# A change to a kernel

A Trainium2 kernel in raw Bass. Each change is traced through the code before it is run; then its result is given, and at the end why.

## The inputs

From the reference program:

~~~python
D_MODEL = 1024
BATCH = 1
SEQ = 256
DEPTH = 2
HEAD_DIM = 64
N_MIXERS = 2
DSW_GROUPS = ((128, 1), (512, 4), (2048, 16))
DSW_N_GROUPS = len(DSW_GROUPS)
DSW_HEADS_PER_GROUP = D_MODEL // (2 * HEAD_DIM)
DSW_HEADS = DSW_N_GROUPS * DSW_HEADS_PER_GROUP
DSW_OUT_WIDTH = DSW_HEADS_PER_GROUP * HEAD_DIM
MOBA_HEADS = D_MODEL // HEAD_DIM
MOBA_BLOCK = 256
MOBA_TOPK = 3
MOBA_Q_CHUNK = 32
D_FF = 4 * D_MODEL
REL_BUCKETS = 32
REL_MAX_DISTANCE = 2048
BIAS_HEADS = max(DSW_HEADS, MOBA_HEADS)
N_A_LAYERS = (DEPTH + 1) // 2
N_B_LAYERS = DEPTH // 2
EPS = 1e-6
NEG = -1e30
SCALE = HEAD_DIM ** -0.5
N_META = 16
N_Q_HEADS = 8
N_KV_HEADS = 2
GROUP = N_Q_HEADS // N_KV_HEADS
ATTN_WIDTH = N_Q_HEADS * HEAD_DIM
KV_WIDTH = N_KV_HEADS * HEAD_DIM
WINDOW = 128
BLOCK = 128
CONV_CH = D_MODEL // 2
CONV_WIDTH = 31
N_BUCKETS = 32
MAX_DISTANCE = 128
D_FF_2 = 2816
N_EXPERTS = 8
TOP_K = 2
D_EXPERT = 1408
N_DENSE = (DEPTH + 1) // 2
N_MOE = DEPTH // 2
ALPHA = (2 * DEPTH) ** 0.25
def setup_inputs(seed=0):
    out = dict(first_inputs(seed))
    for name, value in second_inputs(seed + 1).items():
        if name != "x":
            out[name + "_2"] = value
    return out
def setup_inputs(seed=0):
    import zlib
    import numpy as np
    out = dict(_drawn_inputs(seed))
    spreads = {}
    factors = {'norm_mix': 3.956,
     'a_q_gain': 8.0,
     'a_k_gain': 8.0,
     'b_q_gain': 8.0,
     'b_k_gain': 8.0,
     'conv_b_2': 4.421,
     'conv_ln_g_2': 6.049,
     'conv_ln_b_2': 8.0,
     'sinks_2': 8.0,
     'rel_bias_2': 2.677}
    for name, (base, spread) in spreads.items():
        noise = np.random.default_rng([zlib.crc32(name.encode()), seed]).standard_normal(out[name].shape)
        drawn = base * np.exp(spread * noise) if base else spread * noise
        out[name] = __import__('jax').numpy.asarray(drawn.astype(out[name].dtype))
    for name, factor in factors.items():
        out[name] = (out[name] * factor).astype(out[name].dtype)
    return out
~~~

## The kernel

This version passes the check below. Parts that the changes do not touch are left out, as marked.

~~~python
import math
from contextlib import ExitStack
import numpy as np
import concourse.bass as bass
from concourse import mybir
F32 = mybir.dt.float32
F32R = mybir.dt.float32r
I32 = mybir.dt.int32
ALU = mybir.AluOpType
ACT = mybir.ActivationFunctionType
AX = mybir.AxisListType.X
P = 128
D = 1024
KD = D // P
S = 256
# ... lines 16 to 78 left out
    def of(self, sem, key=0):
        return self.handle(sem), self.value.get((sem, key), 0) if self.dry else self.value[sem, key]
# ... lines 81 to 98 left out
class Wait:
    def __init__(self, eng):
        self.eng, self.seen = eng, {}
    def wait_ge(self, sem, value):
        if value > self.seen.get(sem.name, 0):
            self.eng.wait_ge(sem, value)
            self.seen[sem.name] = value
# ... lines 106 to 137 left out
def model_kernel(nc, w_d, x_d, meta_d, small_d, const_d, look_d, tab1_d, tab2_d, out_d):
    bias_d = nc.dram_tensor("bias_scratch", (56, JB), F32, kind="Internal").ap()
    ctx = ExitStack()
    with ctx:
# ... lines 142 to 152 left out
        RES = sb("res", [P, KD, T])
# ... lines 154 to 325 left out
        def tensor_program(w, pe):
# ... lines 327 to 888 left out
                    for tt in range(2):
                        pe.transpose(PS[b][:, tt * P:(tt + 1) * P], mine[:, tt, :].bitcast(F32), ident)
                    for tt in range(2):
                        ins = pe.matmul(PS[b][:, 256:257], mine[:, tt, :].bitcast(F32), cm[:, tt, x:x + 1], start=tt == 0, stop=tt == 1)
                    ins.then_inc(*m.inc("group_sp", ("select", x)))
                def scatter(x, js):
                    k = x % 2
                    for j in js:
                        b, old = bank(("scatter", x, j), ("added", (x, j)))
                        vacant(old)
                        w.wait_ge(*m.of("expert_low", (x, j // 2)))
                        for i in range(2):
                            o = k * 1024 + (2 * j + i) * P
                            pe.matmul(PS[b][:, i * S:(i + 1) * S], OH[:, o:o + P], SX[k][:, :], start=True, stop=False)
                            ins = pe.matmul(PS[b][:, i * S:(i + 1) * S], OL[:, o:o + P], SX[k][:, :], start=False, stop=True)
                        ins.then_inc(*m.inc("group_sp", ("scatter", x, j)))
                for x in range(8):
                    k, j = x % 2, x // 2
                    mine = slice(k * P, (k + 1) * P)
                    def between(gi, late):
                        if x == 0 and (gi, late) == (0, 0):
                            select(0)
                        if x > 0 and gi == 0:
                            scatter(x - 1, (2, 3) if late else (0, 1))
                        if x < 7 and (gi, late) == (1, 0):
                            select(x + 1)
                        if x < 6 and (gi, late) in ((1, 1), (2, 0)):
                            gather(j + 1, k * 2 + gi - 1, "group_sp")
                    def operand(kt):
                        w.wait_ge(*m.of("gathered_high", (j, kt)))
                        w.wait_ge(*m.of("gathered_low", (j, kt)))
                    turn = gate_up("sp", x, 1, lambda kt, i: GH[j % 2][:, kt, mine], lambda kt, i: GL[j % 2][:, kt, mine], operand, None,
                                   between)
                    down("sp", x, 1, lambda kt, i: SHH[k][:, kt, :], lambda kt, i: SHL[k][:, kt, :],
                         lambda g, kt: turn() if (g, kt) == (1, 0) else None, lambda g, i: [("expert_out", (x, g))])
                scatter(7, range(4))
            def every_token():
                def operand(kt):
                    w.wait_ge(*m.of("again_high", kt))
                    w.wait_ge(*m.of("again_low", kt))
                for x in range(8):
                    k = x % 2
                    turn = gate_up("et", x, 2, xh_t, xl_t, operand, None, lambda gi, late: None)
                    turn()
                    down("et", x, 2, lambda kt, i: EHH[k][:, kt, i * P:(i + 1) * P], lambda kt, i: EHL[k][:, kt, i * P:(i + 1) * P],
                         lambda g, kt: None, lambda g, i: [("summed", (x, g, i))])
                for tt in range(2):
                    for g in range(2):
                        b, old = bank(("back", tt, g), ("back_added", (tt, g)))
                        vacant(old)
                        w.wait_ge(*m.of("summed", (7, g, tt)))
                        for c in range(4):
                            ins = pe.transpose(PS[b][:, c * P:(c + 1) * P], ACC[:, tt, (g * 4 + c) * P:(g * 4 + c + 1) * P], ident)
                        ins.then_inc(*m.inc("group_et", ("back", tt, g)))
            def last_norm(tag, sem, keys):
                b, old = bank((tag, "last_mean"))
                vacant(old)
                for kt in range(KD):
                    w.wait_ge(*m.of(sem, keys[kt // 2]))
                    ins = pe.matmul(PS[b][:, 0:S], ones, RES[:, kt, M:T], start=kt == 0, stop=kt == KD - 1)
                ins.then_inc(*m.inc("last_sum", "mean"))
                b, old = bank((tag, "last_var"))
                vacant(old)
                for kt in range(KD):
                    w.wait_ge(*m.of("last_sq", kt // 2))
                    ins = pe.matmul(PS[b][:, 0:S], ones, SQ[:, kt, M:T], start=kt == 0, stop=kt == KD - 1)
                ins.then_inc(*m.inc("last_sum", "var"))
            warm_up(5)
            mixer(0)
            ffn_block(0)
            mixer(1)
            ffn_block(1)
            last_sums("f1", "mean_e")
            mix_layer(0, "mean_e")
            dense()
            mix_layer(1, "n2")
            route()
# ... lines 966 to 972 stand in the diff
            with w.eng.Else():
                every_token()
                m.other_arm("last_sum")
                last_norm("et", "back_added", [(1, 1)] * 4)
        class Splits:
            def __init__(self, split):
                self.at, self.made, self.split, self.held = 0, 0, split, False
            def enter(self, u):
                while self.made < min(u + NW, N_UNITS) and not self.held:
                    self.split(self.made)
                    self.made += 1
            def hold(self):
                self.held = True
            def go_on(self):
                self.held = False
                self.enter((self.at - 1) // UT)
            def one_ahead(self):
                self.split(self.made)
                self.made += 1
            def take(self, n):
                if self.at % UT == 0:
                    self.enter(self.at // UT)
                self.at += n
            def run(self, n):
                self.take(n)
                if self.at // UT > (self.at - n) // UT and self.at < N_UNITS * UT:
                    self.enter(self.at // UT)
        def unit_event(u):
            return "group", ("unit", u)
        def scalar_program(w, act):
            arm = ["group"]
            def first_half():
                w.wait_ge(*m.of("first_in"))
                act.activation(WH[0][:, 0:HALF], stg[0][:, 0:HALF], ACT.Copy).then_inc(*m.inc("first_high", 0))
            def second_half():
                w.wait_ge(*m.of("w_in0", 0))
                act.activation(WH[0][:, HALF:], stg[0][:, HALF:], ACT.Copy).then_inc(*m.inc("w_high", 0))
                sp.made = 1
            def split(u):
                w.wait_ge(*m.of(f"w_in{u % NS}", u))
                if u >= NW:
                    w.wait_ge(*m.of("group" if u - NW < MOE_UNIT else arm[0], ("unit", u - NW)))
                act.activation(WH[u % NW][:, :], stg[u % NS][:, :], ACT.Copy).then_inc(*m.inc("w_high", u))
            sp = Splits(split)
            def walk(NT, KT, evac=None):
                for nt in range(NT):
                    for kt in range(KT):
                        sp.take(1)
                    if evac is not None:
                        evac(nt)
            def walk_late(NT, KT, evac):
                for nt in range(NT):
                    sp.at += KT
                    evac(nt)
                    sp.enter((sp.at - 1) // UT)
            def bank(key):
                return PS[m.bank.get(key, 0)]
            def rms_high(gname, l, kt, st):
                high = XF[:, kt, 0, :] if gname == "nffn" else XH[:, kt, M:T]
                act.activation(high, RES[:, kt, M:T], ACT.Copy, scale=small(gname, l * 8 + kt)).then_inc(*m.inc("x_high", (st, kt)))
            def turn_pair(tag, a, i, j):
                n = len(j["chunks"])
                for g in range(0, n, 4):
                    nc = min(4, n - g)
                    w.wait_ge(*m.of("group", ("turn", tag, i, g)))
                    if i >= 3:
                        w.wait_ge(*m.of("group", ("pair", tag, (i - 3) // 2 * 2 + 1)))
                    act.activation(a["PT"][i % 3][:, g:g + nc, :].rearrange("p a b -> p (a b)"),
                                   bank(("turn", tag, i, g))[:, 0:nc * P], ACT.Copy).then_inc(*m.inc("turned_p", (tag, i, g)))
            def mixer(l):
                c, a, jobs = MIXER[l], mix1[l], JOBS1[l]
                plan, rest = PLAN1[l]
                D, st, n = c["deep"], f"m{l}", len(JOBS1[l])
                rst = st6[:, 1, 0:2]
                def step(i):
                    if D <= i < n + D:
                        turn_pair(st, a, i - D, jobs[i - D])
# ... lines 1050 to 1297 left out
            def residual(kts, scale, bias):
                for kt in kts:
                    w.wait_ge(*m.of("resid_y", kt))
                    act.activation(RES[:, kt, M:T], YT[kt % 4], ACT.Identity, bias=bias(kt), scale=scale).then_inc(*m.inc("resid", kt))
# ... lines 1302 to 1314 left out
                        act.activation(XTH[:, tt, sl], ZT[:, tt, sl], ACT.Copy).then_inc(*m.inc("xt_high", (tt, q)))
                    if q == 0:
                        w.wait_ge(*m.of("top_gap"))
                        act.activation(s1[:, :, 3:4], s1[:, :, 4:5], ACT.Exp).then_inc(*m.inc("top_exp", 0))
                for kt in range(0, KD, 2):
                    take_out(0, kt, "group")
                    gathered_high(0, kt)
                    gathered_high(0, kt + 1)
            def gate_up(tag, x, nT, HH, between, prev):
                pend = []
                def turn():
                    while pend:
                        gi, n0, nn, i = pend.pop(0)
                        w.wait_ge(*m.of(f"group_{tag}", ("ht", x, gi, i)))
                        if x >= 2:
                            w.wait_ge(*m.of(f"group_{tag}", ("down", x - 2, 1, nT - 1)))
                        act.activation(HH[:, n0:n0 + nn, i * P:(i + 1) * P],
                                       bank((tag, "ht", x, gi, i))[:, 0:nn * P].rearrange("p (a b) -> p a b", a=nn),
                                       ACT.Copy).then_inc(*m.inc(f"h_high_{tag}", (x, gi, i)))
                for gi, (n0, nn) in enumerate(GU):
                    for up in range(2):
                        for kt in range(KD):
                            sp.run(nn)
                        if up == 0:
                            turn()
                            between(gi, 0)
                    for i in range(nT):
                        j = i if nT == 2 else gi % 2
                        w.wait_ge(*m.of(f"group_{tag}", ("gu", x, gi, 0, i)))
                        if j in prev:
                            w.wait_ge(*m.of(f"hidden_{tag}", prev[j]))
                        act.activation(mtmp[j][:, 0:nn * P], bank((tag, "gu", x, gi, 0, i))[:, 0:nn * P],
                                       ACT.Silu).then_inc(*m.inc(f"gate_{tag}", (x, gi, i)))
                        prev[j] = (x, gi, i)
                        pend.append((gi, n0, nn, i))
                    between(gi, 1)
                return turn
            def sparse():
                prev = {}
                def select(x):
                    k, b = x % 2, bank(("select", x))
                    w.wait_ge(*m.of("group_sp", ("select", x)))
                    if x >= 2:
                        w.wait_ge(*m.of("group_sp", ("scatter", x - 2, 3)))
                    act.activation(SX[k][:, :], b[:, 0:256], ACT.Copy).then_inc(*m.inc("slots_copied", x))
                    act.activation(CO[:, k:k + 1], b[:, 256:257], ACT.Copy).then_inc(*m.inc("slots_out", x))
                for x in range(8):
                    k = x % 2
                    def between(gi, late):
                        if x == 0 and (gi, late) == (0, 0):
                            select(0)
                        if x == 0 and gi < 2:
                            residual(range(4 * gi + 2 * late, 4 * gi + 2 * late + 2), ALPHA, lambda kt: AB[:, kt:kt + 1])
                        if x < 7 and (gi, late) == (1, 0):
                            select(x + 1)
                        if x < 6 and (gi, late) in ((1, 1), (2, 0)):
                            gather(x // 2 + 1, k * 2 + gi - 1)
                    turn = gate_up("sp", x, 1, SHH[k], between, prev)
                    for g, kt in DOWN:
                        if (g, kt) == (1, 0):
                            turn()
                        sp.take(4)
                        if kt < 10:
                            continue
                        w.wait_ge(*m.of("group_sp", ("down", x, g, 0)))
                        w.wait_ge(*m.of("slots_out", x))
                        if x >= 1:
                            w.wait_ge(*m.of("expert_low", (x - 1, g)))
                        act.activation(OF[:, g * 512:(g + 1) * 512], bank(("sp", "down", x, g, 0))[:, :], ACT.Copy,
                                       scale=CO[:, k:k + 1]).then_inc(*m.inc("expert_out", (x, g)))
                        w.wait_ge(*m.last("expert_out"))
                        if x >= 2:
                            w.wait_ge(*m.of("group_sp", ("scatter", x - 2, 3)))
                        act.activation(OH[:, k * 1024 + g * 512:k * 1024 + (g + 1) * 512], OF[:, g * 512:(g + 1) * 512],
                                       ACT.Copy).then_inc(*m.inc("expert_high", (x, g)))
            def every_token():
                prev = {}
                w.wait_ge(*m.of("chosen", 1))
                residual(range(KD), 1.0, lambda kt: small("ln1b", KD + kt))
                for kt in range(KD):
                    act.activation(XH[:, kt, :], RES[:, kt, :], ACT.Copy).then_inc(*m.inc("again_high", kt))
                for x in range(8):
                    turn = gate_up("et", x, 2, EHH[x % 2], lambda gi, late: None, prev)
                    turn()
                    for _ in DOWN:
                        sp.take(4)
            w.wait_ge(*m.of("seed"))
            act.activation(st6[:, 5, 62:63], st6[:, 5, 61:62], ACT.Copy).then_inc(*m.step("table"))
            w.wait_ge(*m.of("small_in"))
            mixer(0)
            ffn_block(0)
            mixer(1)
            ffn_block(1)
            split_norm("mean_e", "embb", 0)
            mix_layer(0)
            split_norm("n10", "ln1b", 0)
            dense()
            split_norm("n2", "ln2b", 0)
            mix_layer(1)
            route()
# ... lines 1415 to 1421 stand in the diff
            sp.at, sp.made, w.seen = state[0], state[1], dict(state[2])
            m.count["w_high"] = sp.made
            with w.eng.Else():
                arm[0] = "group_et"
                m.other_arm("resid")
                every_token()
                m.other_arm("last_sq", "last_guess", "last_out")
                last_norm()
        def vector_program(w, vec):
            def first_half():
                w.wait_ge(*m.of("first_high"))
                vec.tensor_tensor(WL[0][:, 0:HALF], stg[0][:, 0:HALF], WH[0][:, 0:HALF].bitcast(F32),
                                  ALU.subtract).then_inc(*m.inc("first_low", 0))
            def second_half():
                w.wait_ge(*m.of("w_high", 0))
                vec.tensor_tensor(WL[0][:, HALF:], stg[0][:, HALF:], WH[0][:, HALF:].bitcast(F32),
                                  ALU.subtract).then_inc(*m.inc("w_low_v", 0))
                sp.made = 1
            def split(u):
                w.wait_ge(*m.of("w_high", u))
                n = VW if u >= MOE_UNIT else UT * P
                vec.tensor_tensor(WL[u % NW][:, 0:n], stg[u % NS][:, 0:n], WH[u % NW][:, 0:n].bitcast(F32),
                                  ALU.subtract).then_inc(*m.inc("w_low_v", u))
            sp = Splits(split)
            def walk(NT, KT, evac=None):
                for nt in range(NT):
                    for kt in range(KT):
                        sp.take(1)
                    if evac is not None:
                        evac(nt)
            def walk_late(NT, KT, evac):
                for nt in range(NT):
                    sp.at += KT
                    evac(nt)
                    sp.enter((sp.at - 1) // UT)
            def bank(key):
                return PS[m.bank.get(key, 0)]
            def rsqrt(a, r, tmp, sem, key):
                vec.tensor_scalar(tmp.bitcast(I32), a.bitcast(I32), 1, None, ALU.logical_shift_right).then_inc(*m.step("v_step"))
                w.wait_ge(*m.last("v_step"))
                vec.tensor_scalar(r.bitcast(I32), tmp.bitcast(I32), -1.0, MAGIC, ALU.mult, ALU.add).then_inc(*m.step("v_step"))
                for n in range(3):
                    w.wait_ge(*m.last("v_step"))
                    vec.tensor_tensor(tmp, r, r, ALU.mult).then_inc(*m.step("v_step"))
                    w.wait_ge(*m.last("v_step"))
                    vec.scalar_tensor_tensor(tmp, tmp, -0.5, a, ALU.mult, ALU.mult).then_inc(*m.step("v_step"))
                    w.wait_ge(*m.last("v_step"))
                    ins = vec.scalar_tensor_tensor(r, tmp, 1.5, r, ALU.add, ALU.mult)
                    if n < 2:
                        ins.then_inc(*m.step("v_step"))
                ins.then_inc(*m.inc(sem, key))
            def token_stats(name, tiles, dst, scale, eps):
                for i, (c, n) in enumerate(tiles):
                    w.wait_ge(*m.of("group", (name, "sum", i)))
                    vec.tensor_scalar(dst[0:n, i:i + 1], bank((name, "sum", i))[0:n, 0:1], scale, eps, ALU.mult,
                                      ALU.add).then_inc(*m.inc("stat", (name, i)))
                w.wait_ge(*m.last("stat"))
            def rms_low(gname, l, kt, st):
                w.wait_ge(*m.of("x_high", (st, kt)))
                high, low = (XF[:, kt, 0, :], XF[:, kt, 1, :]) if gname == "nffn" else (XH[:, kt, M:T], XL[:, kt, M:T])
                vec.scalar_tensor_tensor(low, RES[:, kt, M:T], small(gname, l * 8 + kt), high.bitcast(F32), ALU.mult,
                                         ALU.subtract).then_inc(*m.inc("x_low", (st, kt)))
            def mixer(l):
                c, a, jobs = MIXER[l], mix1[l], JOBS1[l]
                plan, rest = PLAN1[l]
                D, st, n = c["deep"], f"m{l}", len(JOBS1[l])
                ssq, rr, rtmp = st6[:, 3, :], st6[:, 4, :], st6[:, 5, :]
                def step(i):
                    if i < n:
                        j = jobs[i]
                        nk, bias, L, z = j["nk"], j["add"], a["L"][i % D], a["z"][:, i % (D + 2), :]
                        nm = z[:, 0:1]
                        nb = bias.shape[1]
                        wd = nk // nb
                        w.wait_ge(*m.of(f"bias_in{l}", 2 if l == 0 else 0))
                        so_far = HUGE
                        for s0 in range(0, nb, 512 // wd):
                            s1 = min(nb, s0 + 512 // wd)
# ... lines 1500 to 1576 left out
                    vec.tensor_tensor(RES[:, nt, M:T], RES[:, nt, M:T], bank((f"wo{l}", nt))[:, 0:S], ALU.add).then_inc(*m.inc("res", (st, nt)))
# ... lines 1578 to 1615 left out
                    vec.tensor_tensor(RES[:, nt, M:T], RES[:, nt, M:T], XC[:, nt, M:T], ALU.add).then_inc(*m.inc("res", (st, nt)))
# ... lines 1617 to 1862 left out
            def take_out(j, kt, sem):
                q = kt // 4 * 2 + 1
                w.wait_ge(*m.of(sem, ("gather", j, q)))
                if j == 1:
                    w.wait_ge(*m.of("resid", KD - 1))
# ... lines 1868 to 1884 left out
            def residual(kts):
                for kt in kts:
                    y = YT[kt % 4]
                    if kt >= 4:
                        w.wait_ge(*m.of("resid", kt - 4))
# ... lines 1890 to 2013 left out
            def sparse():
                prev = {}
                def scatter(x, js):
                    for j in js:
# ... lines 2018 to 2021 left out
                        else:
                            w.wait_ge(*m.of("resid", 2 * j + 1))
                        vec.tensor_tensor(r, r, bank(("scatter", x, j))[:, :].rearrange("p (a b) -> p a b", a=2),
                                          ALU.add).then_inc(*m.inc("added", (x, j)))
                gates("sp")
                w.wait_ge(*m.of("mean", "n11"))
                for x in range(8):
                    k = x % 2
                    def between(gi, late):
                        if x == 0 and gi < 2:
                            residual(range(4 * gi + 2 * late, 4 * gi + 2 * late + 2))
                        if x > 0 and gi == 0:
                            scatter(x - 1, (2, 3) if late else (0, 1))
                        if x < 6 and k == 0 and gi == 0:
                            choose(x + 2 + late)
                        if x < 6 and (gi, late) in ((1, 1), (2, 0)):
                            gather(x // 2 + 1, k * 2 + gi - 1)
                    turn = gate_up("sp", x, 1, SHH[k], SHL[k], between, prev)
                    for g, kt in DOWN:
                        if (g, kt) == (1, 0):
                            turn()
                        sp.take(4)
                        if kt < 10:
                            continue
                        o = slice(k * 1024 + g * 512, k * 1024 + (g + 1) * 512)
                        w.wait_ge(*m.of("expert_high", (x, g)))
                        vec.tensor_tensor(OL[:, o], OF[:, g * 512:(g + 1) * 512], OH[:, o].bitcast(F32),
                                          ALU.subtract).then_inc(*m.inc("expert_low", (x, g)))
                scatter(7, range(4))
            def every_token():
                prev = {}
                gates("et")
                w.wait_ge(*m.of("mean", "n11"))
                residual(range(KD))
                for kt in range(KD):
                    w.wait_ge(*m.of("again_high", kt))
                    vec.tensor_tensor(XL[:, kt, :], RES[:, kt, :], XH[:, kt, :].bitcast(F32), ALU.subtract).then_inc(*m.inc("again_low", kt))
                    w.wait_ge(*m.of("again_low", kt))
                    w.wait_ge(*m.of("group", ("xt", 1, 1)))
                    vec.tensor_scalar(RES[:, kt, M:T], RES[:, kt, M:T], ALPHA, None, ALU.mult).then_inc(*m.inc("res_scaled", kt))
                for x in range(8):
                    turn = gate_up("et", x, 2, EHH[x % 2], EHL[x % 2], lambda gi, late: None, prev)
                    turn()
                    for g, kt in DOWN:
                        sp.take(4)
                        if kt < 10:
                            continue
                        for tt in range(2):
                            r, c = ACC[:, tt, g * 512:(g + 1) * 512], cm[:, tt, x:x + 1]
                            w.wait_ge(*m.of("group_et", ("down", x, g, tt)))
                            if x == 0:
                                w.wait_ge(*m.of("combine_et"))
                                vec.tensor_scalar(r, bank(("et", "down", x, g, tt))[:, :], c, None, ALU.mult).then_inc(*m.inc("summed", (x, g, tt)))
                            else:
                                w.wait_ge(*m.of("summed", (x - 1, g, tt)))
                                vec.scalar_tensor_tensor(r, bank(("et", "down", x, g, tt))[:, :], c, r, ALU.mult,
                                                         ALU.add).then_inc(*m.inc("summed", (x, g, tt)))
                w.wait_ge(*m.last("res_scaled"))
                for tt in range(2):
                    for g in range(2):
                        r = RES[:, g * 4:g * 4 + 4, M + tt * P:M + (tt + 1) * P]
                        w.wait_ge(*m.of("group_et", ("back", tt, g)))
                        vec.tensor_tensor(r, r, bank(("back", tt, g))[:, :].rearrange("p (a b) -> p a b", a=4),
                                          ALU.add).then_inc(*m.inc("back_added", (tt, g)))
            vec.memset(st6[:, 5, 61:62], 1.0).then_inc(*m.inc("seed", 0))
            w.wait_ge(*m.of("small_in"))
            w.wait_ge(*m.of("x_in"))
            mixer(0)
            ffn_block(0)
            mixer(1)
            ffn_block(1)
            split_norm("mean_e", "embg", "embb", 0)
            w.wait_ge(*m.of("taps_scaled"))
            mix_layer(0, "mean_e")
            split_norm("n10", "ln1g", "ln1b", 0)
            dense()
            split_norm("n2", "ln2g", "ln2b", 0)
            w.wait_ge(*m.of("group", "gains"))
            vec.tensor_copy(GB, bank("gains")[:, 0:17]).then_inc(*m.inc("gains_out", 0))
            mix_layer(1, "n2")
            route()
# ... lines 2103 to 2109 stand in the diff
            m.count["w_low_v"] = sp.made
            with w.eng.Else():
                m.other_arm("resid_y")
                every_token()
                m.other_arm("last_centred", "last_v", "last_step", "last_y")
                last_norm("et")
        def gpsimd_program(w, pool):
            def split(u):
                if u < MOE_UNIT:
                    return
                w.wait_ge(*m.of("w_high", u))
                pool.tensor_tensor(WL[u % NW][:, VW:], stg[u % NS][:, VW:], WH[u % NW][:, VW:].bitcast(F32),
                                   ALU.subtract).then_inc(*m.inc("w_low_g", u))
            sp = Splits(split)
            def walk(NT, KT, evac=None):
                for nt in range(NT):
                    for kt in range(KT):
                        sp.take(1)
                    if evac is not None:
                        evac(nt)
            def square(kt, st):
                pool.tensor_tensor(SQ[:, kt, M:T], RES[:, kt, M:T], RES[:, kt, M:T], ALU.mult).then_inc(*m.inc("x_sq", (st, kt)))
                if kt > 0:
                    w.wait_ge(*m.of("x_sq", (st, kt)))
                    if kt > 1:
                        w.wait_ge(*m.last("squares_added"))
                    pool.tensor_tensor(SQ[:, 0, M:T], SQ[:, 0, M:T], SQ[:, kt, M:T], ALU.add).then_inc(*m.inc("squares_added", (st, kt)))
                if kt == KD - 1:
                    m.also("squares_added", st)
            def toeplitz(dst, row, heads, at, n, rows, name, part):
                src = bass.AP(bias_d.tensor, row * JB + at - (rows - 1), [[1, rows], [JB, heads], [1, n]])
                pool.dma_start(dst, src).then_inc(*m.dma(name, part))
            def mixer(l):
                c, a, jobs = MIXER[l], mix1[l], JOBS1[l]
                plan, rest = PLAN1[l]
                D, st = c["deep"], f"m{l}"
                def step(i):
                    if 1 <= i <= len(jobs) - 2:
                        L = a["L"][(i - 1) % D][:, 0:jobs[i - 1]["nk"]]
                        w.wait_ge(*m.of("recip", (st, i - 1)))
                        pool.tensor_scalar(L, L, a["z"][:, (i - 1) % (D + 2), 4:5], None, ALU.mult).then_inc(*m.inc("shares", (st, i - 1)))
                if l == 0:
                    w.wait_ge(*m.of("w_low_v", 0))
                    pool.tensor_tensor(SQ[:, 0:4, M:T], RES[:, 0:4, M:T], RES[:, 0:4, M:T], ALU.mult).then_inc(*m.inc("x_sq", st))
                for bi, (gi, kind) in enumerate(c["order"]):
                    for kt in range(KD):
                        sp.take(2)
                        if (bi, kt) in plan:
                            step(plan[bi, kt])
                    if kind < 2:
                        for tt in range(2):
                            i = kind * 2 + tt
                            w.wait_ge(*m.of("raw", (l, gi, kind, tt)))
                            if gi >= 1:
                                w.wait_ge(*m.of("head_sum", (l, gi - 1, kind, tt)))
                            w.wait_ge(*m.of("rstd", st))
                            pool.tensor_tensor(sqr[i], raw[i], raw[i], ALU.mult).then_inc(*m.inc("raw_sq", (l, gi, kind, tt)))
                    if l == 0 and bi == 3:
                        for i, (n, row) in enumerate(((8, 0), (8, 8), (8, 16), (16, 24), (8, 40), (8, 48))):
                            w.wait_ge(*m.of("bias_row", i))
                            pool.dma_start(bias_d[row:row + n, :], BUF[i][0:n, :]).then_inc(*m.dma("bias_kept", i))
                        w.wait_ge(*m.of("bias_kept", 5))
                        for g3 in range(3):
                            toeplitz(a["BT"][:, g3 * 8:(g3 + 1) * 8, :], g3 * 8, 8, 127, S, P, "bias_in0", g3)
                    if l == 1 and bi == 0:
                        w.wait_ge(*m.of("group", ("y0", KD - 1)))
                        toeplitz(a["BT"][:, :, :], 24, 16, 127, S, P, "bias_in1", 0)
                for i in rest:
                    step(i)
                walk(KD, c["HG"] // 2)
            def ffn_block(l):
                a, st = ffn[l], f"f{l}"
                for kt in range(KD):
                    w.wait_ge(*m.of("res", (f"m{l}", kt)))
                    square(kt, st)
                def evac(nt):
                    t, u = a["t"][nt % 3], a["u"][nt % 3]
                    w.wait_ge(*m.of("relu", (l, nt)))
# ... lines 2188 to 2190 left out
                walk(32, KD, evac)
                def feed(nt):
                    w.wait_ge(*m.of("res", (st, nt)))
                    w.wait_ge(*m.of("group", (st, "sq")))
                    square(nt, "m1")
                walk(KD, 32, feed if l == 0 else lambda nt: running("f1", "mean_e", nt))
            def running(stage, name, nt):
                if nt in range(1, KD - 1):
                    w.wait_ge(*m.of("res", (stage, nt)))
                    if nt == 1:
                        if stage == "f1":
                            w.wait_ge(*m.of("meta_in"))
                        if stage != "f1":
                            w.wait_ge(*m.of("rstd", "n2" if name == "n11" else {"n10": "mean_e", "n2": "n10"}[name]))
                    else:
                        w.wait_ge(*m.last("res_added"))
                    pool.tensor_tensor(RS, RES[:, 0, :] if nt == 1 else RS, RES[:, nt, :], ALU.add).then_inc(*m.inc("res_added", (name, nt)))
                for kt in SHIFTED.get(nt, ()):
                    if 0 < kt < KD - 1:
                        w.wait_ge(*m.of("shifted_sq", (name, kt)))
                        w.wait_ge(*m.last("sq_added"))
                        pool.tensor_tensor(SQ[:, 0, :], SQ[:, 0, :], SQ[:, kt, :], ALU.add).then_inc(*m.inc("sq_added", (name, kt)))
                if nt == {"n10": KD - 3, "n11": 3}.get(name, KD - 2):
                    sp.hold()
                if nt == KD - 1 and name != "n11":
                    sp.go_on()
            def mix_layer(l):
                a, jobs, tag, done = mix2[l], JOBS2[l], f"b{l}", [0]
                def step(i):
                    if i < len(jobs):
                        j, z = jobs[i], a["z"][:, i % (DEEP + 2), :]
                        L = a["L"][i % DEEP][0:j["nq"], 1:1 + j["nk"]]
                        w.wait_ge(*m.of("recip", (tag, i)))
                        pool.tensor_scalar(L, L, z[0:j["nq"], 4:5], None, ALU.mult).then_inc(*m.inc("shares", (tag, i)))
                def evac(nt):
                    if nt >= FIRST_STEP:
                        for _ in range(2):
                            if done[0] < len(jobs) + BEHIND:
                                step(done[0])
                                done[0] += 1
                w.wait_ge(*m.of("group", ("y1", KD - 1) if l == 0 else ("dn", KD - 1)))
                pool.memset(a["HC"][:, :, 0:30], 0.0).then_inc(*m.inc("pad_zero", l))
                pool.memset(a["KT"][:, 0:1], 0.0).then_inc(*m.inc("key_zero", l))
                pool.tensor_copy(a["BB"][0][:, :, 0], small("sinks", l * 8, 8)).then_inc(*m.inc("sink_in", (l, 0)))
                pool.tensor_copy(a["BB"][1][:, :, 0], small("sinks", l * 8, 8)).then_inc(*m.inc("sink_in", (l, 1)))
                pool.tensor_copy(a["BM"][:, :, 0], small("sinks", l * 8, 8)[0:M]).then_inc(*m.inc("sink_in", l))
                toeplitz(a["BB"][1][:, :, 1 + M:1 + T], 40, 8, 127, S, P, f"band_in{l}", 0)
                toeplitz(a["BB"][1][:, :, 1:1 + M], 48, 8, 271 - 144, M, P, f"band_in{l}", 1)
                toeplitz(a["BB"][0][:, :, 1 + M:1 + M + P], 40, 8, 127 + P, P, P, f"band_in{l}", 2)
                toeplitz(a["BB"][0][:, :, 1:1 + M], 48, 8, 271 - 16, M, P, f"band_in{l}", 3)
                toeplitz(a["BM"][:, :, 1:1 + M], 48, 8, 271, M, M, f"band_in{l}", 4)
                walk(30, KD, evac)
                walk(KD, 4)
                walk(KD, 4)
                walk(KD, KD, lambda nt: running(f"o{l}", f"n1{l}", nt))
            def experts():
                for x in range(8):
                    for n0, nn in GU:
                        for kt in range(2 * KD):
                            sp.run(nn)
                    for kt in range(22):
                        sp.take(4)
            w.wait_ge(*m.of("x_in"))
            pool.dma_start(T1[:, :], tab1_d).then_inc(*m.dma("tab1_in"))
            pool.dma_start(T2[:, :], tab2_d).then_inc(*m.dma("tab2_in"))
            pool.dma_start(LOOK[:, :], look_d).then_inc(*m.dma("look_in"))
            pool.dma_start(RES[:, :, 0:M], meta_d).then_inc(*m.dma("meta_in"))
            mixer(0)
            ffn_block(0)
            mixer(1)
            ffn_block(1)
            mix_layer(0)
            walk(44, KD)
            walk(KD, 22, lambda nt: running("d", "n2", nt))
            mix_layer(1)
            w.wait_ge(*m.of("top_gap"))
            sp.go_on()
# ... lines 2268 to 2274 stand in the diff
            with w.eng.Else():
                experts()
        def sync_program(w, sync):
            sync.dma_start(SM[:, :], small_d).then_inc(*m.dma("small_in"))
            sync.dma_start(RES[:, :, M:T], x_d).then_inc(*m.dma("x_in"))
            sync.dma_start(stg[0][:, 0:HALF], w_d[0][:, 0:HALF]).then_inc(*m.dma("first_in"))
            sync.dma_start(stg[0][:, HALF:], w_d[0][:, HALF:]).then_inc(*m.dma("w_in0", 0))
            for u in range(1, N_UNITS):
                if u == 2:
                    sync.dma_start(CS[:, :], const_d).then_inc(*m.dma("consts_in"))
                if u >= NS:
                    w.wait_ge(*m.of("w_high", u - NS))
                    w.wait_ge(*m.of("w_low_v", u - NS))
                    if u - NS >= MOE_UNIT:
                        w.wait_ge(*m.of("w_low_g", u - NS))
                sync.dma_start(stg[u % NS][:, :], w_d[u]).then_inc(*m.dma(f"w_in{u % NS}", u))
            for j in range(4):
                w.wait_ge(*m.of("last_out", 2 * j + 1))
                sync.dma_start(out_d[:, 2 * j:2 * j + 2, :], RES[:, 2 * j:2 * j + 2, M:T]).then_inc(*m.dma("out_kept", j))
            w.wait_ge(*m.of("out_kept", 3))
        dry = Dry()
        for program in (tensor_program, scalar_program, vector_program, gpsimd_program, sync_program):
            program(Wait(dry), dry)
        m.restart()
        block = ctx.enter_context(nc.Block())
        @block.sync
        def _(eng):
            sync_program(Wait(eng), nc.sync)
        @block.gpsimd
        def _(eng):
            gpsimd_program(Wait(eng), nc.gpsimd)
        @block.scalar
        def _(eng):
            scalar_program(Wait(eng), nc.scalar)
        @block.vector
        def _(eng):
            vector_program(Wait(eng), nc.vector)
        @block.tensor
        def _(eng):
            tensor_program(Wait(eng), nc.tensor)
def feature_tiles(w):
    k, n = w.shape
    return w.reshape(k // P, P, n // P, P).transpose(2, 0, 1, 3).reshape(-1, P, P)
def head_tiles(w, groups, mixer):
    k, n = w.shape
    t = w.reshape(k // P, P, 3, groups, 2, 2, P)
    return np.concatenate([t[:, :, kind, mixer["groups"][gi][1], mixer["groups"][gi][2]].transpose(0, 2, 1, 3).reshape(-1, P, P)
                           for gi, kind in mixer["order"]])
def token_tiles(w):
    k, n = w.shape
    t = w.reshape(k // P, P, n // 512, 4, P).transpose(2, 0, 3, 1, 4)
    return np.concatenate([t[g, kt] for g, kt in DOWN])
def gate_up_tiles(a, b):
    parts = []
    for n0, n1 in ((0, 4), (4, 8), (8, 11)):
        for w in (a, b):
            t = w[:, n0 * P:n1 * P]
            parts.append(t.reshape(KD, P, n1 - n0, P).transpose(0, 2, 1, 3).reshape(-1, P, P))
    return np.concatenate(parts)
def paired_tiles(a, b):
    k, n = a.shape
    return np.stack([feature_tiles(a).reshape(n // P, k // P, P, P), feature_tiles(b).reshape(n // P, k // P, P, P)],
                    axis=1).reshape(-1, P, P)
def weight_stream(i):
    parts = [head_tiles(i["a_w_qkv"][0], 3, MIXER[0]), feature_tiles(i["a_w_o"][0]),
             feature_tiles(i["ffn_w1"][0]), feature_tiles(i["ffn_w2"][0]),
             head_tiles(i["b_w_qkv"][0], 2, MIXER[1]), feature_tiles(i["b_w_o"][0]),
             feature_tiles(i["ffn_w1"][1]), feature_tiles(i["ffn_w2"][1])]
    heads = np.arange(512).reshape(2, 4, 64).transpose(1, 0, 2).reshape(-1)
    for l in range(2):
        w = i["w_in_2"][l]
        parts += [paired_tiles(w[:, 1280:1792], w[:, 768:1280]), feature_tiles(w[:, heads]), feature_tiles(w[:, 512:768]),
                  feature_tiles(w[:, 1792:])]
        parts += [feature_tiles(i["w_attn_proj_2"][l][heads]), feature_tiles(i["w_conv_proj_2"][l]), feature_tiles(i["w_out_2"][l])]
        if l == 0:
            parts += [paired_tiles(i["ffn_w_gate_2"][0], i["ffn_w_up_2"][0]), feature_tiles(i["ffn_w_down_2"][0])]
        else:
# ... lines 2352 to 2387 left out
~~~

## The check

Each version is built for the chip and then run in the instruction-level simulator with its race detector on. The run must end, and the outputs must be finite and agree with the reference within bounds. A version can fail by a data race, a semaphore race, a deadlock, NaN or inf, wrong values, a read of memory that it has not written, or a refusal by the build. The simulator fills memory that was never written with NaN and refuses most reads of bytes that still belong to an earlier tile.

## Change 1, to the kernel above

~~~diff
--- before.py
+++ after.py
@@ -966,7 +966,7 @@
             w.wait_ge(*m.of("count_in"))
             few = w.eng.value_load(CNI[0:1, 0:1])
             state = (list(line), list(frees), at[0], dict(w.seen))
-            with w.eng.If(few <= P):
+            with w.eng.If(few <= 0):
                 sparse()
                 last_norm("sp", "added", [(7, j) for j in range(4)])
             line[:], frees[:], at[0], w.seen = state[0], state[1], state[2], dict(state[3])
@@ -1415,7 +1415,7 @@
             w.wait_ge(*m.of("count_in"))
             few = w.eng.value_load(CNI[0:1, 0:1])
             state = (sp.at, sp.made, dict(w.seen))
-            with w.eng.If(few <= P):
+            with w.eng.If(few <= 0):
                 arm[0] = "group_sp"
                 sparse()
                 last_norm()
@@ -2103,7 +2103,7 @@
             w.wait_ge(*m.of("count_in"))
             few = w.eng.value_load(CNI[0:1, 0:1])
             state = (sp.at, sp.made, dict(w.seen))
-            with w.eng.If(few <= P):
+            with w.eng.If(few <= 0):
                 sparse()
                 last_norm("sp")
             sp.at, sp.made, w.seen = state[0], state[1], dict(state[2])
@@ -2268,7 +2268,7 @@
             w.wait_ge(*m.of("count_in"))
             few = w.eng.value_load(CNI[0:1, 0:1])
             state = (sp.at, sp.made, dict(w.seen))
-            with w.eng.If(few <= P):
+            with w.eng.If(few <= 0):
                 experts()
             sp.at, sp.made, w.seen = state[0], state[1], dict(state[2])
             m.count["w_low_g"] = sp.made - MOE_UNIT
~~~

### Trace

1. The hunks, in order.
 - Hunk 1 (TensorE): the `If` test goes from `few <= P` to `few <= 0`. It guards `sparse()` with `last_norm("sp", ...)`, else `every_token()`.
 - Hunk 2 (ScalarE): same test, guarding `arm[0]`, `sparse()` and `last_norm()`.
 - Hunk 3 (VectorE): same test.
 - Hunk 4 (GpSimd): same test, guarding `experts()`.
 - No buffer, bank, semaphore or shape is altered. The sync queue has no branch.

2. Could the engines take different arms? All four wait on `count_in`, load `CNI[0:1, 0:1]` and compare with 0. With 256 tokens and top-2 of 8 experts, a count that bounds expert load is positive. The lines that build CNI are left out, but every engine reads the same word, so the choice agrees. The Else arm now runs.

3. Do the stream counts hold in the Else arm? ScalarE restores `sp.at, sp.made, w.seen` and sets `m.count["w_high"] = sp.made`. VectorE does this for `w_low_v`, and GpSimd sets `w_low_g` to `sp.made - MOE_UNIT`. At runtime one arm's increments happen, so totals start at the branch value. Both arms walk 8 experts with GU widths 4, 4, 3 over KD twice, then 22 steps of 4. That is 176 + 88 = 264 tiles per expert in each. The sync waits on `w_high`, `w_low_v` and `w_low_g` keep their values.

4. Is a weight slot freed by a semaphore nobody raises? ScalarE's split waits `"group" if u - NW < MOE_UNIT else arm[0]`, and the Else sets `arm[0] = "group_et"`, the semaphore raised by this arm. This closes.

5. Do reused semaphores agree? `resid` and `resid_y` are rewound by `other_arm`, and both arms raise them for kt 0 to 7 in order. `last_sum`, `last_sq` and `last_out` are rewound too. The sync wait `last_out, 2 * j + 1` can therefore be met.

6. Arithmetic: ScalarE writes RES as YT times 1.0 plus `ln1b`. VectorE takes the low part and multiplies by ALPHA, and the expert sum comes back through four transposes per bank. The sparse arm uses ALPHA with `AB` instead. If AB holds ALPHA times ln1b (its write is left out), the values agree. The ACC chain waits `summed (x - 1, g, tt)`, and the back transposes wait `summed (7, g, tt)`. The final add waits `m.last("res_scaled")`.

7. Does ScalarE order its own write of RES before reading it? The write is `act.activation(RES[:, kt, M:T], YT[kt % 4], ACT.Identity, ...)` with an increment of `resid`, for kt 0 to 7. Next comes `act.activation(XH[:, kt, :], RES[:, kt, :], ACT.Copy)` for kt 0 to 7, with no wait between.
 - kt = 0: VectorE's `residual` waits `resid, kt - 4` for kt >= 4. Its `resid_y` 4 follows `resid` 0, and ScalarE waited on `resid_y` 4. This closes.
 - kt = 3: closed likewise through `resid_y` 7.
 - kt = 4: `resid` 4 would be observed only by a `resid_y` 8, which does not exist. The read of RES[:, 4, :] has no wait covering that write.
 - kt = 7: the write is the eighth ScalarE instruction before its read, also uncovered.

8. Does FIFO order cover it? The Trainium skill's VectorE page measures a ScalarE accumulator output read stale as the next op's `scale` without a semaphore. It also says one intervening DVE op removes the effect on that engine. With seven instructions between, the chip's bytes are probably right, but that is distance, not a semaphore.
 - The sparse arm waits `slots_out` and `m.last("expert_out")` for ScalarE's own results, and VectorE's Else arm waits `again_low` on itself before overwriting RES. A detector that demands completion before a same-engine read meets an unordered pair at kt 4.

9. VectorE's read of RES in the low-part subtraction waits `again_high, kt`. ScalarE is strict FIFO and that increment follows the resid writes, so stale data is unlikely. The scaling of RES comes after `again_high`, `again_low` and `("xt", 1, 1)`, so the readers named there are done.

10. Weighing: branch agreement, counts, slots and values close. The open place is `RES[:, kt, :]` for kt 4 to 7, written and read by ScalarE in an arm now taken. The forecast is a data race there, with real doubt about whether the detector accepts queue order at that distance. Otherwise the version passes.

Verdict before the run: it fails with a data race (chance of passing: 45 in 100).

### Result

The version failed with a data race.

~~~text
RaceCondition: Single-core race (core 0)
READ(res) without proper synchronization with prior op WRITE(res) which is Activation instruction #1024, but this READ is only synchronized with Activation instructions through #1023.
Prior Instruction I-5228 : ACT Activation wait:S[s_resid_y]>=10 out=[dt.float32@res_set+1104:[[2176, 128], [1, 256]]] in=[dt.float32@sq_set:[[2176, 128], [1, 256]], dt.float32@small_set+76:[[468, 128], [1, 1]], 1, 0] func=ActivationFunctionType.Identity  update:S[s_resid]++1
Current Instruction I-5239 : ACT Activation out=[dt.float32r@xx_set+2176:[[4352, 128], [1, 272]]] in=[dt.float32@res_set+1088:[[2176, 128], [1, 272]], 0, 1, 0] func=ActivationFunctionType.Copy  update:S[s_again_high]++1
~~~

## Trying a fix

Step 7 found this. The message's write at `res_set+1104` is `RES[:, 4, M:T]` (4 * 272 + 16), instruction #1024; its read at `res_set+1088` is `RES[:, 4, :]`, synchronized only through #1023. ScalarE needs a wait on its last `resid` increment before the `again_high` copies.

~~~diff
--- before.py
+++ after.py
@@ -1392,4 +1392,5 @@
                 w.wait_ge(*m.of("chosen", 1))
                 residual(range(KD), 1.0, lambda kt: small("ln1b", KD + kt))
+                w.wait_ge(*m.of("resid", KD - 1))
                 for kt in range(KD):
                     act.activation(XH[:, kt, :], RES[:, kt, :], ACT.Copy).then_inc(*m.inc("again_high", kt))
~~~

One wait after `residual` counts all eight `resid` increments, so it covers kt 4 to 7 and leaves no increment uncounted. `other_arm` rewinds the count, and both arms raise `resid` in the same order, so the value can be reached; VectorE's `resid_y` needs nothing after it, so no cycle arises. The risk is a second fault in left-out code of this newly taken arm, such as a buffer overlap or `last_norm`. Chance of passing: 77 in 100.

The patched version passed the check.

The run confirms that one wait for the last `resid` increment removes the reported race, and that the patched version passes with the Else arm taken; it was not run on a chip. The patch cures the fault with a little more order than needed: the copies of kt 0 to 3 now also wait for the write of kt 7. The change stays whole. The try's claims that `other_arm` rewinds the count and that no cycle arises rest partly on left-out lines, the body of `other_arm` and the rest of VectorE's `residual`; the run ended and passed, which agrees with them. The printed lines show no other place to mend.

## Why change 1 failed

The checker's message gives the rule: a same-engine read needs proof that the write completed, and queue order is not that proof. Before the change `few <= P` held for the tested inputs (inferred from the results), so this loop stood in the arm not taken.

The Trainium skill's Vector page measures a same-engine stale read on ScalarE for an accumulator output used as the next op's `scale`. Here seven activations lie between write and read, so harm on a chip is unlikely but unsettled.

The trace in hindsight. The forecast of a data race was right, and step 7 decided it. Steps 3 and 7 hold on a recount: 176 + 88 = 264 tiles per expert, and each uncovered read is the eighth ScalarE compute instruction after its write.

The result settles step 8's doubt: the checker does not accept queue order at that distance. It also confirms that the Else arm ran on ScalarE (step 2), since the read updates `s_again_high`. The patched version's pass agrees with the counts, slots and values of steps 3 to 6.

Step 2 rested on the unprinted making of CNI, step 5 on the body of `other_arm`, and step 6 on the unprinted write of `AB`.

To carry over. When a changed condition sends execution into an arm the tested inputs did not take before, check that arm's same-engine write-then-read pairs. Compute how far the waits that the engine has passed, on its own semaphores or through another engine, prove its own writes: here a lag of four rows left the last four unproven.
